# A change to a kernel

A Trainium2 kernel in Tile. Each change is traced through the code before it is run; then its result is given, and at the end why.

## The inputs

From the reference program:

~~~python
D_MODEL = 1024
BATCH = 1
SEQ = 512
DEPTH = 2
DEEPNORM_ALPHA = (2 * DEPTH) ** 0.25
DEEPNORM_BETA = (8 * DEPTH) ** -0.25
LN_EPS = 1e-5
RMS_EPS = 1e-6
NUM_BUCKETS = 32
REL_MAX_DIST = 2048
REL_HEADS = 4
GDN_HEADS = 6
GDN_DK = 128
GDN_DV = 128
GDN_CONV = 4
GDN_CHUNK = 64
GDN_QK = GDN_HEADS * GDN_DK
GDN_V = GDN_HEADS * GDN_DV
SWA_CONFIGS = ((128, 1), (512, 4), (2048, 16))
SWA_GROUPS = len(SWA_CONFIGS)
SWA_HEADS = 4
SWA_HEAD_DIM = 64
SWA_BLOCK = 128
SWA_QKV = SWA_GROUPS * SWA_HEADS * SWA_HEAD_DIM
SWA_OUT = SWA_HEADS * SWA_HEAD_DIM
DIFF_HEADS = 4
DIFF_HEAD_DIM = 64
DIFF_QK = DIFF_HEADS * 2 * DIFF_HEAD_DIM
DIFF_V = DIFF_HEADS * 2 * DIFF_HEAD_DIM
Q_BLOCK = 128
GLA_HEADS = 4
GLA_DK = 64
GLA_DV = 128
GLA_GATE_RANK = 16
GLA_GATE_TAU = 16.0
GLA_CHUNK = 64
GLA_QK = GLA_HEADS * GLA_DK
GLA_V = GLA_HEADS * GLA_DV
D_FF = 2816
FFN_CONV = 3
EVEN_SIZES = (GDN_QK, GDN_QK, GDN_V, GDN_V, GDN_HEADS, GDN_HEADS, SWA_QKV, SWA_QKV, SWA_QKV)
~~~

The reference program's inputs, by name, type and shape:

~~~text
x: float32 [1, 512, 1024]
rel_bias: float32 [32, 4]
w_in_even: float32 [1, 1024, 5388]
gdn_conv_w: float32 [1, 4, 2304]
gdn_a_log: float32 [1, 6]
gdn_dt_bias: float32 [1, 6]
gdn_norm_w: float32 [1, 128]
w_out_even: float32 [1, 1024, 1024]
w_in_odd: float32 [1, 1024, 3088]
diff_lambda: float32 [1, 4, 64]
diff_norm_w: float32 [1, 128]
gla_w_gate: float32 [1, 16, 256]
gla_b_gate: float32 [1, 256]
gla_norm_w: float32 [1, 128]
w_out_odd: float32 [1, 1024, 1024]
ffn_w_up: float32 [2, 1024, 5632]
ffn_conv_w: float32 [2, 3, 5632]
ffn_conv_b: float32 [2, 5632]
ffn_w_down: float32 [2, 2816, 1024]
ln_g: float32 [2, 2, 1024]
ln_b: float32 [2, 2, 1024]
~~~

## The kernel

This version passes the check below. Parts that the changes do not touch are left out, as marked.

~~~python
import math
from contextlib import ExitStack
import numpy as np
import concourse.bass as bass
import concourse.tile as tile
from concourse import mybir
F32 = mybir.dt.float32
F32R = mybir.dt.float32r
I32 = mybir.dt.int32
AF = mybir.ActivationFunctionType
ALU = mybir.AluOpType
AX = mybir.AxisListType
PSUM = bass.MemoryType.PSUM
P = 128
S = 512
# ... lines 16 to 58 left out
U_GG = U_D0 + 22
U_GLA = U_GG + 1
# ... lines 61 to 68 left out
ODD_SEQ = "0D12G3abcd"
# ... lines 70 to 72 left out
LEAD = 3
# ... lines 74 to 82 left out
EVEN = dict(hop=500.0, burst=900, slack=300.0, serial=True, turn=350, tables=False, urge=2, ahead=2, mean=6000, gates=5000,
            taken=500, lse=3000)
ODD = dict(hop=400.0, burst=1e9, slack=300.0, serial=False, turn=150, tables=False, urge=2, ahead=2, taken=500)
# ... lines 86 to 127 left out
class Scratch:
# ... lines 129 to 132 left out
    def room(self, own=False):
        return sum(isinstance(i, int) or not own for i in self.free)
    def get(self, name, own=False):
        n = next(j for j, i in enumerate(self.free) if isinstance(i, int) or not own)
        i = self.free.pop(n)
        if isinstance(i, int):
            x = self.pool.tile([P, S], F32, name=self.t.nm(name), tag=f"x{i}", bufs=1)
        else:
            x = i[1][:, i[0], :]
        self.of[id(x)] = (i, x)
        return x
    def put(self, *xs):
        for x in xs:
            self.free.append(self.of.pop(id(x))[0])
class Trunk:
# ... lines 148 to 158 left out
    def setup(self):
# ... lines 160 to 193 left out
        self.V, self.A = Eng(self, "DVE", nc.vector), Eng(self, "ACT", nc.scalar)
        self.G, self.T = Eng(self, "POOL", nc.gpsimd), Eng(self, "PE", nc.tensor)
        self.enter(EVEN)
        for what, a, e in START:
            if what == "x":
                hi, lo = self.xh[:, a, :], self.xl[:, a, :]
                nc.scalar.copy(out=hi, in_=self.h[:, a, :])
                nc.vector.tensor_tensor(out=lo, in0=self.h[:, a, :], in1=hi.bitcast(F32), op=ALU.subtract)
            else:
                u, w = first[what]
                self.split(u, *w, nc.scalar, nc.vector, slice(a * P, e * P))
# ... lines 205 to 211 left out
    def run(self, chain, prio=1):
        c = Chain(chain, self.clk["PE"], prio)
        self.chains.append(c)
        self.poll(self.burst)
        return c
# ... lines 217 to 226 left out
        last, before = None, t0
# ... lines 228 to 263 left out
    def until(self, ok):
        if not ok():
            self.poll()
        while not ok():
            self.step()
# ... lines 269 to 272 left out
    def fetch(self, u):
# ... lines 274 to 276 left out
        self.A.copy(out=wh, in_=raw)
        on_pool = u in POOL_SPLIT
        yield 0, "POOL" if on_pool else "DVE"
        (self.G if on_pool else self.V).tensor_tensor(out=wl, in0=raw, in1=wh.bitcast(F32), op=ALU.subtract)
        self.pre[u] = (wh, wl)
    def ask(self, u):
        if u not in self.pre and u not in self.asked:
            self.asked[u] = self.run(self.fetch(u), 2)
    def tile_of(self, u, ahead):
# ... lines 286 to 290 left out
        self.until(lambda: u in self.pre)
        w = self.pre.pop(u)
        ps = self.dps()
# ... lines 294 to 300 left out
    def by_token(self, us, n, chunk, ahead, take):
# ... lines 302 to 305 left out
        for i, u in enumerate(us):
# ... lines 307 to 311 left out
            self.until(lambda: u in self.pre)
# ... lines 313 to 341 left out
    def bias_table(self):
        X, V, G, A, T = self.X, self.V, self.G, self.A, self.T
        yield BIAS_AT
        while X.room() < 12 or X.room(True) < 5:
            yield None
        tiles = [X.get("rb", True), X.get("rp", True)]
        rb, hi, lo = tiles[0][0:33, 0:4], tiles[1][0:33, 0:4], tiles[1][0:33, 4:8]
        G.memset(rb, NEG)
        G.dma_start(rb[0:32, :], self.relb)
        hi, lo = hi.bitcast(F32R), lo.bitcast(F32R)
        tab = self.tc.dram_tile([4, L_TAB], F32, name="tab")
        parts = []
        for a in range(0, L_TAB, S):
# ... lines 355 to 358 left out
            parts.append((a, n, oh, tb))
        yield 4000
        A.copy(out=hi, in_=rb)
        V.tensor_tensor(out=lo, in0=rb, in1=hi.bitcast(F32), op=ALU.subtract)
        yield 0
        for a, n, oh, tb in parts:
            ps = self.sps("ptab")
            oh = oh.bitcast(F32R)
            T.matmul(ps[0:4, :n], lhsT=hi, rhs=oh, start=True, stop=False)
            T.matmul(ps[0:4, :n], lhsT=lo, rhs=oh, start=False, stop=True)
# ... lines 369 to 383 left out
    def unit(self, u, pool=None):
        nc = self.nc
        if u in self.asked:
            self.until(lambda: u in self.pre)
# ... lines 388 to 396 left out
        nc.tensor.matmul(ps, lhsT=wh, rhs=ah, start=first, stop=False)
        nc.tensor.matmul(ps, lhsT=wh, rhs=al, start=False, stop=False)
        nc.tensor.matmul(ps, lhsT=wl, rhs=ah, start=False, stop=last)
    def split(self, u, raw, wh, wl, A, V, w=slice(0, KD * P)):
        if u in NARROW:
            raw, lo = (x[:, w].rearrange("p (k n) -> p k n", n=P) for x in (raw, wh))
            hi = lo[:, :, 0:64]
            raw, lo = raw[:, :, 0:64], lo[:, :, 64:P]
        else:
            raw, hi, lo = raw[:, w], wh[:, w], wl[:, w]
        A.copy(out=hi, in_=raw)
        V.tensor_tensor(out=lo, in0=raw, in1=hi.bitcast(F32), op=ALU.subtract)
# ... lines 409 to 418 left out
    def sps(self, n="ps"):
# ... lines 420 to 440 left out
    def add_norm(self, gemm, idx, nxt, nh):
        nc, tc = self.nc, self.tc
        h, last, pin = self.h, not nxt, tc.keep_in_program_order
        V, G, A = nc.vector, nc.gpsimd, nc.scalar
        with tc.tile_pool(name=f"ln{idx}", bufs=1, reuse_waits="tile") as lp:
# ... lines 446 to 448 left out
            def square(ft, a, e):
                q = lp.tile([P, S], F32, name=self.nm("sq"), tag="sq", bufs=2)
# ... lines 451 to 458 left out
            def parts(x):
                hi, lo = (lp.tile([P, S], F32R, name=self.nm(i), tag="sq", bufs=2) for i in ("hi", "lo"))
                A.copy(out=hi, in_=x)
                V.tensor_tensor(out=lo, in0=x, in1=hi.bitcast(F32), op=ALU.subtract)
                return hi, lo
# ... lines 464 to 472 left out
            p1, p2 = parts(s1)
            def pilot():
# ... lines 475 to 477 left out
                A.copy(out=pil, in_=pp)
                self.logexp()
                for ft in range(4, 8):
                    V.scalar_tensor_tensor(out=h[:, ft, :], in0=h[:, ft, :], scalar=ALPHA, in1=pil,
                                           op0=ALU.mult, op1=ALU.subtract)
                for ft in range(4):
                    G.tensor_tensor(out=h[:, ft, :], in0=h[:, ft, :], in1=pil, op=ALU.subtract)
# ... lines 485 to 494 left out
            def rest(a, e, mid=None):
# ... lines 496 to 501 left out
            def stats(a, e):
# ... lines 503 to 510 left out
                V.tensor_tensor(out=rs, in0=sd, in1=rs, op=ALU.subtract)
# ... lines 512 to 514 left out
            def norm(a, e, mean, sd):
                def centre(ft):
                    V.tensor_tensor(out=h[:, ft, a:e], in0=h[:, ft, a:e], in1=mean, op=ALU.subtract)
                for ft in range(AHEAD):
                    centre(ft)
                for ft in range(8):
# ... lines 521 to 530 left out
                    if not last:
                        G.tensor_tensor(out=self.xl[:, ft, a:e], in0=hs, in1=xh.bitcast(F32), op=ALU.subtract)
# ... lines 533 to 541 left out
            rest(0, HS)
            rest(HS, S, first)
# ... lines 544 to 548 left out
    def mixed(self, o, order):
        nc = self.nc
        for k in order:
            nc.scalar.copy(out=self.xh[:, k, :], in_=o[k])
            nc.vector.tensor_tensor(out=self.xl[:, k, :], in0=o[k], in1=self.xh[:, k, :].bitcast(F32), op=ALU.subtract)
# ... lines 554 to 565 left out
    def ffn(self, layer, nxt):
        nc, tc = self.nc, self.tc
        V, G, A = nc.vector, nc.gpsimd, nc.scalar
        u0, d0 = (U_F0, U_D0) if layer == 0 else (U_F1, U_D1)
        with tc.tile_pool(name=f"ff{layer}", bufs=1) as fp:
# ... lines 571 to 573 left out
            for n, ps in enumerate(self.stream(range(u0, u0 + 2 * NF))):
# ... lines 575 to 587 left out
                else:
                    V.scalar_tensor_tensor(out=y, in0=y, scalar=b, in1=gate, op0=ALU.add, op1=ALU.mult)
                    A.copy(out=ah[:, f, :], in_=y)
                    G.tensor_tensor(out=al[:, f, :], in0=y, in1=ah[:, f, :].bitcast(F32), op=ALU.subtract)
# ... lines 592 to 607 left out
    def even(self):
        nc, tc = self.nc, self.tc
        V, A = self.V, self.A
        o = {}
        mp = tc.alloc_tile_pool(name="even", bufs=1, reuse_waits="tile")
        X = self.X = Scratch(self, mp, 43, self.h)
# ... lines 614 to 629 left out
            return range(U_Z + i, U_Z + i + 1)
        units = [U_AB] + [u for x in seq for u in of(x)]
        def tile_of(u):
            return self.tile_of(u, units[units.index(u) + 1 :][: self.plan["ahead"]])
        self.run(self.bias_chain(bg), 2)
        wa, wb = (self.pre.pop(u) for u in units[:2])
        pa, pb = self.dps(), self.dps()
        for k in range(KD + 1):
            if k < KD:
                self.narrow(pa, wa, k, self.xh[:, k, :], self.xl[:, k, :])
            if k:
                self.mm3(pb, wb, k - 1, self.xh[:, k - 1, :], self.xl[:, k - 1, :], k == 1, k == KD)
        self.clk["PE"] += 1067 * KD
        self.run(self.gates(pa, g, t1))
        heads = {}
        def lane(hds):
            for hd in hds:
                while len(heads.get(hd, ())) < 3 or "dt" not in g or X.room() < HEAD_ROOM:
                    yield None
                yield from self.gdn_head(hd, *heads[hd], g, o, t1)
        def conv(ps, y, tile_i, q, tiles):
            A.activation(out=y, in_=ps, func=AF.Copy, scale=self.p("gconv", tile_i * 4 + 3))
            for sft in (1, 2, 3):
                yield 0, "DVE"
                V.scalar_tensor_tensor(out=y[:, sft:], in0=ps[:, : S - sft], scalar=self.p("gconv", tile_i * 4 + 3 - sft),
                                       in1=y[:, sft:], op0=ALU.mult, op1=ALU.add)
            while "dt" not in g:
                yield None
            yield 0, "ACT"
            A.activation(out=q, in_=y, func=AF.Silu)
            X.put(y)
            yield self.plan["taken"]
            tiles.append(q)
        for i in range(LANES):
            self.run(lane(range(i, GH, LANES)))
        self.run(self.gdn_out(g, o))
        taken = [[], []]
        vts = [[], [], []]
        def pairs():
            for pair in range(2):
                yield from self.swa_pair(pair, taken[pair], vts, bg, o, mp, t1)
        self.run(pairs())
        def take(ps, x, d, out):
            A.copy(out=x.rearrange("p (r s) -> p r s", r=d), in_=ps.rearrange("p (s r) -> p r s", r=d))
            yield self.plan["taken"]
            out.append(x)
        def zgate(hd, ps, zs):
            A.activation(out=zs, in_=ps, func=AF.Silu)
            while "out" not in g:
                yield None
            yield 0, "DVE"
            V.tensor_tensor(out=o[hd], in0=o[hd], in1=zs, op=ALU.mult)
            X.put(zs)
        def keep_in(ps, x, out):
            A.copy(out=x, in_=ps)
            yield self.plan["taken"]
            out.append(x)
        def values(i, u):
            def chunk(x, c):
                return x.rearrange("p (s r) -> p r s", r=4)[:, c, :] if i else x[:, c * P : (c + 1) * P]
            def take_(b, ps):
                self.until(lambda: X.room() >= 1)
                self.run(keep_in(ps, X.get("vt"), vts[i]), 2)
            self.by_token(range(u, u + 2), HS, chunk, units[units.index(u) + 2 :], take_)
        for x in seq:
            u, i = of(x)[0], int(x[1])
            if x[0] == "h":
                heads[i] = []
                for j, off in enumerate((6, 0, 12)):
                    ps = pb if u + j == units[1] else tile_of(u + j)
                    self.until(lambda: X.room() >= TILE_ROOM)
                    self.run(conv(ps, X.get("cv"), off + i, X.get("qkv"), heads[i]), 2)
            elif x[0] == "q":
# ... lines 703 to 711 stand in the diff
                    self.run(take(ps, X.get("sq"), 4 if int(x[2]) else 1, taken[i]), 2)
            elif x[0] == "v":
                values(i, u)
            else:
                ps = tile_of(u)
                self.until(lambda: X.room() >= 1)
                self.run(zgate(i, ps, X.get("zs")), 2)
        self.drain()
        self.mixed(o, EVEN_ORDER)
        mp.release()
        for k in range(KD):
            nc.sync.dma_start(self.h[:, k, :], self.xt[:, k, :])
        self.out_proj(U_OE, EVEN_ORDER, 0, range(U_F0, U_F0 + 3))
    def bias_chain(self, bg):
        yield from self.bias_table()
        self.toeplitz(bg[0], O_G0, 256)
        self.toeplitz(bg[1], O_G1, P)
        self.toeplitz(bg[2], O_G2, P)
    def gates(self, ps, g, t1):
        nc, tc, X = self.nc, self.tc, self.X
        V, A, T = self.V, self.A, self.T
        R = 38
        z, t, gb, eg = X.get("z"), X.get("t"), X.get("gb"), X.get("eg")
        self.logexp()
        A.copy(out=z[0:R, :], in_=ps[64 : 64 + R, :])
        V.tensor_tensor(out=z[0:R, :], in0=ps[0:R, :], in1=z[0:R, :], op=ALU.add)
        A.activation(out=z[0:R, :], in_=z[0:R, :], func=AF.Identity, scale=self.p("gsc")[0:R], bias=self.p("gbi")[0:R])
        A.activation(out=t[0:R, :], in_=z[0:R, :], func=AF.Abs)
        A.activation(out=t[0:R, :], in_=t[0:R, :], func=AF.Exp, scale=-1.0)
        A.activation(out=t[0:R, :], in_=t[0:R, :], func=AF.Ln, bias=self.one[0:R])
        V.scalar_tensor_tensor(out=t[0:R, :], in0=z[0:R, :], scalar=0.0, in1=t[0:R, :], op0=ALU.max, op1=ALU.add)
        A.activation(out=gb[0:R, :], in_=t[0:R, :], func=AF.Exp, scale=-1.0)
        al = t1("al", 1, 1)
        A.activation(out=al[32:R], in_=self.p("alog")[32:R], func=AF.Exp)
        V.tensor_scalar(out=t[32:R, :], in0=t[32:R, :], scalar1=al[32:R], scalar2=-1.0, op0=ALU.mult, op1=ALU.mult)
        V.tensor_tensor_scan(out=gb[32:R, :], data0=self.c("scan")[32:R], data1=t[32:R, :], initial=0.0,
                             op0=ALU.mult, op1=ALU.add)
        gd = tc.dram_tile([GH, S], F32, name="gd")
        nc.scalar.dma_start(gd, gb[32:R, :])
        ge = tc.dram_tile([GH, S], F32, name="ge")
        A.activation(out=eg[32:R, :], in_=gb[32:R, :], func=AF.Exp)
        nc.scalar.dma_start(ge, eg[32:R, :])
        yield self.plan["gates"]
        pg = self.sps("pg")
        for c in range(NCH):
            T.transpose(out=pg[:, c * R : (c + 1) * R], in_=gb[0:R, c * P : (c + 1) * P], identity=self.ident[0:R, 0:R])
        gc = t1("gc", NCH * R, 1)
        A.copy(out=gc, in_=pg[:, : NCH * R])
        gcv = gc.rearrange("p (c r) -> p r c", r=R)
        egn = t1("egn", GH * NCH, 1)
        ekd = t1("ekd", GH * NCH, 1)
        egnv = egn.rearrange("p (h c) -> p h c", c=NCH)
        ekdv = ekd.rearrange("p (h c) -> p h c", c=NCH)
        A.activation(out=egnv, in_=gcv[:, 32:R, :], func=AF.Exp)
        V.tensor_scalar(out=egn, in0=egn, scalar1=-1.0, scalar2=None, op0=ALU.mult)
        X.put(z, t, gb, eg)
        dts, gams = [], []
        for hd in range(GH):
            gams.append(X.get("gam"))
            nc.scalar.dma_start(gams[hd], bass.AP(tensor=gd.tensor, offset=gd.offset + hd * S, ap=[[0, P], [1, S]]))
        yield 0
        for hd in range(GH):
            gam = gams[hd]
            V.tensor_tensor(out=ekdv[:, hd, :], in0=gam.rearrange("p (c t) -> p c t", t=P)[:, :, P - 1],
                            in1=gcv[:, 32 + hd, :], op=ALU.subtract)
            dt = X.get("dt")
            for c in range(NCH):
                V.scalar_tensor_tensor(out=dt[:, c * P : (c + 1) * P], in0=gam[:, c * P : (c + 1) * P],
                                       scalar=gcv[:, 32 + hd, c : c + 1], in1=self.c("maskT"),
                                       op0=ALU.subtract, op1=ALU.add)
            A.activation(out=dt, in_=dt, func=AF.Exp)
            X.put(gam)
            dts.append(dt)
            yield FREE
        A.activation(out=ekd, in_=ekd, func=AF.Exp)
        g.update(dt=dts, ge=ge, gcv=gcv, egnv=egnv, ekdv=ekdv)
    def gdn_head(self, hd, kt, qt, vt, g, o, t1):
        nc, X = self.nc, self.X
        V, G, A, T = self.V, self.G, self.A, self.T
# ... lines 791 to 806 left out
        A.copy(out=ktm, in_=pk)
# ... lines 808 to 820 left out
        V.tensor_tensor(out=at, in0=pqk, in1=dt, op=ALU.mult)
        yield FREE
        tt, y, u = col("tt"), col("yy"), col("uu")
        V.tensor_scalar(out=tt, in0=ss, scalar1=RMS_EPS, scalar2=None, op0=ALU.add)
        yield from self.rsqrt(tt, y, u)
        acol, rt = col("acol"), col("rt")
        V.tensor_tensor(out=acol, in0=y, in1=y, op=ALU.mult)
        V.tensor_tensor(out=acol, in0=acol, in1=gcv[:, hd, :], op=ALU.mult)
        V.tensor_tensor(out=rt, in0=tt, in1=y, op=ALU.mult)
# ... lines 830 to 835 left out
        four = [slice(32 * b, 32 * b + 32) for b in range(4)]
# ... lines 837 to 850 left out
        V.tensor_tensor(out=xt, in0=xt, in1=mb("i32"), op=ALU.add)
        V.transpose(out=xx[:, P : 2 * P], in_=xx[:, 0:P])
# ... lines 853 to 863 left out
        A.activation(out=dt, in_=qt, func=AF.Square, scale=0.128)
# ... lines 865 to 870 left out
        for l in range(4):
            py = part(self.sps("py"), 0, 32)
# ... lines 873 to 882 left out
            V.tensor_tensor(out=xt, in0=xt, in1=pz, op=ALU.subtract)
            V.transpose(out=xx[:, P : 2 * P], in_=xx[:, 0:P])
            yield 0
        py = part(self.sps("py"), 0, 32)
# ... lines 887 to 890 left out
        V.tensor_copy(out=ym[four[1]], in_=py[four[1]])
        A.copy(out=ym[four[3]], in_=py[four[3]])
        for b in range(4):
            (G.tensor_copy if b % 2 else A.copy)(out=dg(xf3, b, b), in_=xt[four[b]])
# ... lines 895 to 897 left out
        ps = self.sps("pz")
# ... lines 899 to 903 left out
        V.tensor_scalar(out=x64[four[1], :, 0:32], in0=pw[four[1]], scalar1=-1.0, scalar2=None, op0=ALU.mult)
        V.tensor_scalar(out=dg(xf3, 2, 3), in0=pz[four[2]], scalar1=-1.0, scalar2=None, op0=ALU.mult)
        A.activation(out=dg(xf3, 0, 1), in_=pz[four[0]], func=AF.Copy, scale=-1.0)
        yield 0
        py = part(self.sps("py"), 0, 64)
# ... lines 909 to 911 left out
        V.tensor_copy(out=y64, in_=py[64:128])
# ... lines 913 to 916 left out
        V.tensor_scalar(out=xf3[0:64, :, 64:128], in0=pz[0:64], scalar1=-1.0, scalar2=None, op0=ALU.mult)
        X.put(xx, x6)
        yield 0
        while X.room() < 3 or not X.room(True):
            yield None
        o[hd] = X.get("o", True)
        de, sq = X.get("de"), X.get("sq")
        st = None
        for c in range(NCH):
# ... lines 926 to 945 left out
            A.copy(out=ch(o[hd], c), in_=po)
            A.activation(out=ch(sq, c), in_=po, func=AF.Square)
            st = sn
            yield 0
        G.tensor_tensor(out=sq, in0=sq, in1=dt, op=ALU.add)
        X.put(xf, vp, kt, kd, de, at, qe)
        while X.room(True) < 2:
            yield None
        hi, lo = X.get("hi", True), X.get("lo", True)
        A.copy(out=hi.bitcast(F32R), in_=sq)
        G.tensor_tensor(out=lo.bitcast(F32R), in0=sq, in1=hi, op=ALU.subtract)
        X.put(sq)
        self.chains.append(Chain(self.gdn_mean(hd, hi, lo, g), self.clk["POOL"] + self.plan["mean"], 2))
    def rsqrt(self, x, y, u):
        V = self.V
        V.tensor_scalar(out=u.bitcast(I32), in0=x.bitcast(I32), scalar1=1, scalar2=None, op0=ALU.arith_shift_right)
        V.tensor_scalar(out=y.bitcast(I32), in0=u.bitcast(I32), scalar1=-1, scalar2=0x5F3759DF, op0=ALU.mult, op1=ALU.add)
        for _ in range(3):
            yield 0
            V.scalar_tensor_tensor(out=u, in0=y, scalar=-0.5, in1=y, op0=ALU.mult, op1=ALU.mult)
            V.tensor_tensor(out=u, in0=u, in1=x, op=ALU.mult)
            V.scalar_tensor_tensor(out=y, in0=u, scalar=1.5, in1=y, op0=ALU.add, op1=ALU.mult)
    def gdn_mean(self, hd, sq, lo, g):
        T = self.T
        pm = self.sps("pm")
        T.matmul(pm, lhsT=self.onesP, rhs=sq.bitcast(F32R), start=True, stop=False)
        T.matmul(pm, lhsT=self.onesP, rhs=lo.bitcast(F32R), start=False, stop=True)
        self.A.copy(out=g["dt"][hd], in_=pm)
        self.X.put(sq, lo)
        g.setdefault("done", []).append(hd)
        yield FREE
    def gdn_out(self, g, o):
        A, V = self.A, self.V
        while len(g.get("done", ())) < GH:
            yield None
        eps, ms = self.gdneps, g["dt"]
        V.tensor_copy(out=eps, in_=ms[g["done"][-1]][:, 0:1])
        V.memset(eps, 1.28e-4 * RMS_EPS)
        self.logexp()
        for hd in range(GH):
            A.activation(out=ms[hd], in_=ms[hd], func=AF.Ln, bias=eps)
        for hd in range(GH):
            A.activation(out=ms[hd], in_=ms[hd], func=AF.Exp, scale=-0.5)
        for hd in range(GH):
            yield FREE
            ms = g["dt"][hd]
            V.scalar_tensor_tensor(out=o[hd], in0=o[hd], scalar=self.p("gnorm"), in1=ms,
                                   op0=ALU.mult, op1=ALU.mult)
            self.X.put(ms)
        g["out"] = True
    def swa_pair(self, pair, taken, vts, bg, o, mp, t1):
        X = self.X
        V, G, A, T = self.V, self.G, self.A, self.T
        def perm(x):
            return x.rearrange("p (s r) -> p r s", r=4)
        def v2(x):
            return x.rearrange("p (r s) -> p r s", r=4)
        mx = t1("mx", 24, 2)
        sc = {}
        held = []
        for g in range(3):
            while len(taken) < 2 * g + 2 or X.room() < 5 or not self.bias:
                yield None
            q, k = taken[2 * g : 2 * g + 2]
            for hh in range(2):
                r = slice(64 * hh, 64 * hh + 64)
                hd = 2 * pair + hh
                tiles = []
                for n in range(NCH):
                    w = 256 if g == 0 and n > 0 else P
                    if n == 0 or (g == 0 and n == 2):
                        x = X.get("sc")
                        held.append(x)
                        off = 0
                    dst = x[:, off : off + w]
                    off += w
                    bias = bg[0][:, hd, 256 - w : 256] if g == 0 else bg[g][:, hd, :]
                    k0 = n * P + P - w
                    ps = self.sps("sps")
                    if g == 0:
                        m = max(0, 256 - w)
                        self.scores(ps[:, : w + m], q, k, hh, slice(n * P, (n + 1) * P), slice(k0, k0 + w + m))
                    else:
                        T.matmul(ps[:, :w], lhsT=q[r, n * P : (n + 1) * P], rhs=k[r, k0 : k0 + w], start=True, stop=True)
                    ci = hh * 12 + g * NCH + n
                    V.tensor_tensor_reduce(out=dst, in0=ps[:, :w], in1=bias, scale=0.125, scalar=-3e38,
                                           op0=ALU.add, op1=ALU.max, accum_out=mx[:, ci : ci + 1])
# ... lines 1033 to 1039 stand in the diff
            tr = t1("tr", P, 2)
            V.tensor_copy(out=tr[0:24, :], in_=pr[0:24, 0:P])
            for hh in range(2):
                G.dma_start(rw[hh : hh + 1, :], tr[12 * hh : 12 * hh + 12, :])
            yield 2500
        def combine(rw, op, out):
            V.tensor_tensor(out=rw[0:2, S : 2 * S], in0=rw[0:2, S : 2 * S], in1=rw[0:2, 2 * S : 3 * S], op=op)
            V.tensor_tensor(out=perm(out[0:2, :]), in0=perm(rw[0:2, 0:S]), in1=v2(rw[0:2, S : 2 * S]), op=op)
        yield 0
        rw = mp.tile([2, 3 * S], F32, name=self.nm("rw"), tag="rw", bufs=1)
        yield from rows(mx, rw)
        mrow = X.get("mrow")
        combine(rw, ALU.max, mrow)
        yield 0
        pm = self.sps("pmx")
        for g in range(3):
            for n in range(NCH):
                src = perm(mrow[0:2, :])[:, n, :] if g else mrow[0:2, n * P : (n + 1) * P]
                T.transpose(out=pm[:, (g * NCH + n) * 2 : (g * NCH + n) * 2 + 2], in_=src, identity=self.ident[0:2, 0:2])
        X.put(mrow)
        nm = t1("negm", 24, 2)
        V.tensor_scalar(out=nm, in0=pm[:, 0:24], scalar1=-1.0, scalar2=None, op0=ALU.mult)
        ls = t1("ls", 24, 2)
        for g in range(3):
            for hh in range(2):
                for n in range(NCH):
                    ci = (g * NCH + n) * 2 + hh
                    li = hh * 12 + g * NCH + n
                    dst, k0, w = sc[g, hh][n]
                    A.activation(out=dst, in_=dst, func=AF.Exp, bias=nm[:, ci : ci + 1], accum_out=ls[:, li : li + 1])
                yield 0 if g == 0 and hh == 1 else FREE
        po = self.sps("po")
        for g in range(3):
            while len(vts[g]) < 2:
                yield None
            pts = {}
            temps = []
            for hh in range(2):
                blocks = [(n, k0 // P + i, dst[:, i * P : (i + 1) * P]) for n in range(NCH)
                          for dst, k0, w in (sc[g, hh][n],) for i in range(w // P)]
                for a in range(0, len(blocks), 4):
                    while X.room() < 1:
                        yield None
                    pt = self.sps("pt")
                    part = blocks[a : a + 4]
                    for i, (n, kb, src) in enumerate(part):
                        T.transpose(out=pt[:, i * P : (i + 1) * P], in_=src, identity=self.ident)
                    tt = X.get("pt")
                    temps.append(tt)
                    w = len(part) * P
                    (A.copy if hh else V.tensor_copy)(out=tt[:, :w], in_=pt[:, :w])
                    for i, (n, kb, src) in enumerate(part):
                        pts.setdefault((hh, n), []).append((kb, tt[:, i * P : (i + 1) * P]))
                    yield FREE
            yield 0
            for n in range(NCH):
                for i in range(len(pts[0, n])):
                    for hh in range(2):
                        r = slice(64 * hh, 64 * hh + 64)
                        kb, src = pts[hh, n][i]
                        if g == 0:
                            dst = po[r, n * P : (n + 1) * P]
                        else:
                            dst = perm(po)[r, n, :]
                        f = kb % 2 * HS + P * pair + 64 * hh
                        T.matmul(dst, lhsT=vts[g][kb // 2][:, f : f + 64], rhs=src,
                                 start=(g == 0 and n == 0 and i == 0), stop=(g == 2 and n == NCH - 1))
                yield FREE
            X.put(*temps)
        X.put(*held)
        if pair:
            X.put(*(x for v in vts for x in v))
        rw = mp.tile([2, 3 * S], F32, name=self.nm("rw"), tag="rw", bufs=1)
        yield from rows(ls, rw)
        lrow = X.get("lrow")
        combine(rw, ALU.add, lrow)
        A.activation(out=lrow[0:2, :], in_=lrow[0:2, :], func=AF.Ln)
        A.activation(out=lrow[0:2, :], in_=lrow[0:2, :], func=AF.Exp, scale=-1.0)
        yield self.plan["lse"]
        pr = self.sps("prd")
        T.matmul(pr, lhsT=self.c("sel")[0:2], rhs=lrow[0:2, :], start=True, stop=True)
        X.put(lrow)
        while X.room() < 2 or not X.room(True):
            yield None
        rd = X.get("rd")
        A.copy(out=rd, in_=pr)
        o[6 + pair] = X.get("o", True)
        V.tensor_tensor(out=o[6 + pair], in0=po, in1=rd, op=ALU.mult)
        X.put(rd)
        yield FREE
    def odd(self):
        nc, tc = self.nc, self.tc
        V, A = self.V, self.A
        o = {}
        mp = tc.alloc_tile_pool(name="odd", bufs=1, reuse_waits="tile")
        X = self.X = Scratch(self, mp, 42)
# ... lines 1136 to 1143 left out
        V.tensor_scalar(out=wgs, in0=self.c("scan", 0, 256)[0:80], scalar1=0.0, scalar2=None, op0=ALU.mult)
        for i in (0, 32):
            A.copy(out=wgs[i : i + 16], in_=wg)
        V.tensor_tensor(out=wgs[64:80], in0=wg, in1=wgs[0:16].bitcast(F32), op=ALU.subtract)
        lp = t1("lp", 256, 1)
        nc.scalar.dma_start(lp, bass.AP(tensor=self.lamp.tensor, offset=self.lamp.offset, ap=[[0, P], [1, 256]]))
        self.toeplitz(bd, O_DIFF, S)
        l4 = lp.rearrange("p (a d) -> p a d", d=64)
        l2 = t1("l2", 4, 1)
        prod = t1("prod", 128, 1)
        prod2 = prod.rearrange("p (a d) -> p a d", d=64)
        V.tensor_tensor(out=prod2, in0=l4[:, 0:4:2, :], in1=l4[:, 1:4:2, :], op=ALU.mult)
        V.tensor_reduce(out=l2[:, 0:2], in_=prod2, op=ALU.add, axis=AX.X)
        A.activation(out=l2[:, 0:2], in_=l2[:, 0:2], func=AF.Exp)
        V.tensor_tensor(out=l2[:, 2:3], in0=l2[:, 0:1], in1=l2[:, 1:2], op=ALU.subtract)
        neglam = t1("neglam", 1, 1)
        V.tensor_scalar(out=neglam, in0=l2[:, 2:3], scalar1=LAM_INIT, scalar2=-1.0, op0=ALU.add, op1=ALU.mult)
        dnw = t1("dnw", 1, 1)
        V.tensor_scalar(out=dnw, in0=self.p("dnorm"), scalar1=1.0 - LAM_INIT, scalar2=None, op0=ALU.mult)
        ngb = t1("ngb", 2, 1)
        V.tensor_scalar(out=ngb, in0=self.p("glab", 0, 2), scalar1=-1.0, scalar2=None, op0=ALU.mult)
        units = [U_GG + i for i in range(LEAD)]
        lead = dict(zip(units, self.lead(units)))
        self.enter(ODD)
        seq = {"G": range(U_GLA + 4, U_GLA + 8), "D": range(U_DIF, U_DIF + 4)}
        for i in range(4):
            seq["0123"[i]] = range(U_DIF + 4 + 2 * i, U_DIF + 6 + 2 * i)
            seq["abcd"[i]] = range(U_R + i, U_R + i + 1)
        rest = list(range(U_GG + LEAD, U_GLA + 4)) + [u for x in ODD_SEQ for u in seq[x]]
        def tile_of(u):
            return self.tile_of(u, rest[rest.index(u) + 1 :][: self.plan["ahead"]])
        cs, qk, vts, done = [], [], {}, []
        self.run(self.gla_gates(lead[U_GG], wgs, ngb, cs))
        def keep_in(ps, x, out, scale=None):
            if scale is None:
                A.copy(out=x, in_=ps)
            else:
                A.activation(out=x, in_=ps, func=AF.Copy, scale=scale)
            out.append(x)
            yield FREE
        for i in range(4):
            u = U_GLA + i
            ps = lead[u] if u in lead else tile_of(u)
            self.run(keep_in(ps, X.get("gqk"), qk, None if i % 2 else 0.125))
            if i % 2:
                self.run(self.gla_pair(i // 2, cs, qk, vts, gm, o, t1, done))
        def values(u, key):
            vts[key] = []
            def take(c, ps):
                self.until(lambda: X.room() >= 1)
                self.run(keep_in(ps, X.get("vt"), vts[key]))
            self.by_token(range(u, u + 4), S, lambda x, c: x[:, c * P : (c + 1) * P],
                          rest[rest.index(u) + 4 :], take)
        heads = {}
        def diffs():
            for hd in range(4):
                while len(heads.get(hd, ())) < 2 or len(vts.get("D", ())) < NCH or X.room() < 6:
                    yield None
                yield from self.diff_head(hd, *heads[hd], vts["D"], bd, neglam, dnw, o, t1)
            X.put(*vts["D"])
        self.run(diffs())
        def gate(i, ps, x):
            A.activation(out=x, in_=ps, func=AF.Silu)
            while i not in done:
                yield None
            yield 0, "DVE"
            V.tensor_tensor(out=o[4 + i], in0=o[4 + i], in1=x, op=ALU.mult)
            X.put(x)
        for x in ODD_SEQ:
            u = seq[x][0]
            if x in "GD":
                values(u, x)
            elif x in "0123":
                hd = heads[int(x)] = []
                ps = tile_of(u)
# ... lines 1219 to 1226 stand in the diff
                self.run(gate("abcd".index(x), ps, X.get("rs")), 2)
        self.drain()
        self.mixed(o, ODD_ORDER)
        mp.release()
        self.out_proj(U_OO, ODD_ORDER, 2, range(U_F1, U_F1 + 3))
    def gla_gates(self, ps, wg, ngb, cs):
        X = self.X
        V, A, T = self.V, self.A, self.T
        gd, gx = X.get("gd"), X.get("gx", True)
        gs = gx.bitcast(F32R)
        V.tensor_scalar(out=gs[0:80, :], in0=self.c("scan")[0:80], scalar1=0.0, scalar2=None, op0=ALU.mult)
        A.copy(out=gd[0:16, :], in_=ps[64:80, :])
        V.tensor_tensor(out=gd[0:16, :], in0=ps[0:16, :], in1=gd[0:16, :], op=ALU.add)
        A.copy(out=gs[0:16, :], in_=gd[0:16, :])
        V.tensor_tensor(out=gs[32:48, :], in0=gd[0:16, :], in1=gx[0:16, :], op=ALU.subtract)
        A.copy(out=gs[64:80, :], in_=gd[0:16, :])
        yield 0
        for pr in range(2):
            py = self.sps("gate")
            T.matmul(py, lhsT=wg[:, pr * P : (pr + 1) * P], rhs=gs[0:80, :], start=True, stop=True)
            z, t = X.get("z"), X.get("t")
            A.activation(out=z, in_=py, func=AF.Identity, scale=-1.0, bias=ngb[:, pr : pr + 1])
            A.activation(out=t, in_=z, func=AF.Abs)
            A.activation(out=t, in_=t, func=AF.Exp, scale=-1.0)
            A.activation(out=t, in_=t, func=AF.Ln, bias=self.one)
            V.scalar_tensor_tensor(out=t, in0=z, scalar=0.0, in1=t, op0=ALU.max, op1=ALU.add)
            c = X.get("cs")
            V.tensor_tensor_scan(out=c, data0=self.c("scan"), data1=t, initial=0.0, op0=ALU.mult, op1=ALU.add)
            cs.append(c)
            X.put(z, t)
            yield FREE
        X.put(gd, gx)
    def gla_pair(self, pr, cs, qk, vts, gm, o, t1, done):
        X = self.X
        V, G, A, T = self.V, self.G, self.A, self.T
        rr = (slice(0, 64), slice(64, 128))
        def ch(x, n):
            return x[:, n * P : (n + 1) * P]
        def v3(x):
            return x.rearrange("p (c t) -> p c t", t=P)
        while len(cs) <= pr or len(qk) < 2 * pr + 2 or X.room() < 8:
            yield None
        c = cs[pr]
        q, k = qk[2 * pr : 2 * pr + 2]
        dgt = X.get("dg")
        dg = dgt.rearrange("p (c b n) -> p c b n", b=2, n=64)
        ats = [X.get("ga"), X.get("ga")]
        for hh in range(2):
            G.memset(v3(ats[hh])[64:128, :, 0:64], 0.0)
        def factors(l):
            s = 1 << (l - 1)
            nb = S // (2 * s)
            e, qq, kk = X.get("e"), X.get("qq"), X.get("kk")
            cv = c.rearrange("p (m t) -> p m t", t=2 * s)
            ref = cv[:, :, s - 1 : s].to_broadcast([P, nb, 2 * s])
            V.tensor_tensor(out=e.rearrange("p (m t) -> p m t", t=2 * s), in0=cv, in1=ref, op=ALU.subtract)
            A.activation(out=e, in_=e, func=AF.Abs)
            A.activation(out=e, in_=e, func=AF.Exp, scale=-1.0 / 16)
            yield 0
            V.tensor_tensor(out=qq, in0=q, in1=e, op=ALU.mult)
            G.tensor_tensor(out=kk, in0=k, in1=e, op=ALU.mult)
            X.put(e)
            return qq, kk
        own = t1("own", 8, 2)
        V.tensor_tensor(out=own, in0=q[:, 63::64], in1=k[:, 63::64], op=ALU.mult)
        nxt = yield from factors(1)
        for l in range(1, 8):
            qq, kk = nxt
            if l < 7:
                while X.room() < 3:
                    yield None
                nxt = yield from factors(l + 1)
            pa = self.sps("pa")
# ... lines 1300 to 1316 left out
            else:
# ... lines 1318 to 1323 left out
                for hh in range(2):
                    A.copy(out=v3(ats[hh])[0:64, :, 64:128], in_=pa3[rr[hh]])
                    for b in range(2):
                        A.copy(out=v3(ats[hh])[rr[b], :, 64 * b : 64 * b + 64], in_=dg[rr[hh], :, b, :])
                X.put(qq, kk, dgt)
                yield FREE
        while X.room() < 3:
            yield None
        e = X.get("e0")
        A.activation(out=e, in_=c, func=AF.Exp, scale=-1.0 / 16)
# ... lines 1334 to 1337 left out
        V.tensor_tensor(out=v3(c), in0=v3(c), in1=v3(c)[:, :, P - 1 : P].to_broadcast([P, NCH, P]), op=ALU.subtract)
        A.activation(out=c, in_=c, func=AF.Exp, scale=1.0 / 16)
        V.tensor_tensor(out=k, in0=c, in1=k, op=ALU.mult)
# ... lines 1341 to 1346 left out
        A.copy(out=kt[:, : 3 * P], in_=pk[:, : 3 * P])
# ... lines 1348 to 1359 left out
        for n in range(NCH - 1):
            s_ = t1("gs", P, 6)
            if n == 0:
                A.copy(out=s_, in_=ch(pt, 0))
            else:
                V.scalar_tensor_tensor(out=s_, in0=sts[-1], scalar=gl[:, n : n + 1], in1=ch(pt, n),
                                       op0=ALU.mult, op1=ALU.add)
            sts.append(s_)
        yield 0
        for hh in range(2):
            po = self.sps("po")
            for n in range(NCH):
                if n:
                    T.matmul(ch(po, n), lhsT=qe[rr[hh], n * P : (n + 1) * P], rhs=sts[n][rr[hh]], start=True, stop=False)
                T.matmul(ch(po, n), lhsT=ch(ats[hh], n), rhs=ch(vt[n], 2 * pr + hh), start=(n == 0), stop=True)
            ss = t1("gss", NCH, 4)
            for n in range(NCH):
                A.activation(out=ch(ats[hh], n), in_=ch(po, n), func=AF.Square, accum_out=ss[:, n : n + 1])
            yield 0
            yield from self.norm_out(po, ss, o, 4 + 2 * pr + hh, self.p("lnorm"), t1)
            done.append(2 * pr + hh)
        X.put(qe, *ats)
        if len(done) == 4:
            X.put(*vt)
    def diff_head(self, hd, q, k, vt, bd, neglam, dnw, o, t1):
        X = self.X
        V, A, T = self.V, self.A, self.T
        def ch(x, n):
            return x[:, n * P : (n + 1) * P]
        ob, ss = X.get("ob"), t1("dss", NCH, 2)
        ready = []
        def scores(qb):
            w = P * (qb + 1)
            off = S - w
            pr = []
            mx, ls = t1("dmx", 2, 4), t1("dls", 2, 4)
            for cc in range(2):
                ps = self.sps("dsc")
                n = max(w, 256)
                self.scores(ps[:, :n], q, k, cc, slice(qb * P, (qb + 1) * P), slice(0, n))
                x = X.get("dx")
                V.tensor_tensor_reduce(out=x[:, :w], in0=ps[:, :w], in1=bd[:, hd, off:S], scale=0.125, scalar=-3e38,
                                       op0=ALU.add, op1=ALU.max, accum_out=mx[:, cc : cc + 1])
                pr.append(x)
                yield FREE
            V.tensor_scalar(out=mx, in0=mx, scalar1=-1.0, scalar2=None, op0=ALU.mult)
            for cc in range(2):
                A.activation(out=pr[cc][:, :w], in_=pr[cc][:, :w], func=AF.Exp, bias=mx[:, cc : cc + 1],
                             accum_out=ls[:, cc : cc + 1])
            V.reciprocal(out=ls, in_=ls)
            V.tensor_scalar(out=ls[:, 1:2], in0=ls[:, 1:2], scalar1=neglam, scalar2=None, op0=ALU.mult)
            V.tensor_scalar(out=pr[1][:, :w], in0=pr[1][:, :w], scalar1=ls[:, 1:2], scalar2=None, op0=ALU.mult)
            V.scalar_tensor_tensor(out=pr[0][:, :w], in0=pr[0][:, :w], scalar=ls[:, 0:1], in1=pr[1][:, :w],
                                   op0=ALU.mult, op1=ALU.add)
            X.put(pr[1])
            ready.append(pr[0])
        def values(qb):
            w = P * (qb + 1)
            pt = self.sps("dpt")
            for kb in range(qb + 1):
                T.transpose(out=ch(pt, kb), in_=ch(ready[qb], kb), identity=self.ident)
            at = X.get("dat")
            A.copy(out=at[:, :w], in_=pt[:, :w])
            X.put(ready[qb])
            yield 0
            po = self.sps("dpo")
            for kb in range(qb + 1):
                T.matmul(po[:, 0:P], lhsT=ch(at, kb), rhs=ch(vt[kb], hd), start=(kb == 0), stop=(kb == qb))
            V.tensor_copy(out=ch(ob, qb), in_=po[:, 0:P])
            A.activation(out=at[:, 0:P], in_=po[:, 0:P], func=AF.Square, accum_out=ss[:, qb : qb + 1])
            X.put(at)
            yield FREE
        yield from scores(0)
        for qb in range(NCH):
            while X.room() < 4:
                yield None
            if qb < NCH - 1:
# ... lines 1437 to 1443 stand in the diff
        r = (slice(0, 64), slice(64, 128))
        for c in range(2):
            hi = x[c].bitcast(F32R)
            self.A.copy(out=hi[r[c]], in_=ps[r[c]])
            self.V.tensor_tensor(out=hi[r[1 - c]], in0=ps[r[c]], in1=x[c][r[c]], op=ALU.subtract)
        yield self.plan["taken"]
        out.append(x)
# ... lines 1451 to 1466 stand in the diff
        rs, u = (t1(f"n{i}", NCH, 4) for i in "yu")
        yield from self.rsqrt(ss, rs, u)
        while X.room() < 1:
            yield None
        y = X.get("on")
        for n in range(NCH):
            c = slice(n * P, (n + 1) * P)
            V.tensor_scalar(out=y[:, c], in0=po[:, c], scalar1=rs[:, n : n + 1], scalar2=None, op0=ALU.mult)
        yield 0
        pt = self.sps("ont")
        for n in range(NCH):
            c = slice(n * P, (n + 1) * P)
            self.T.transpose(out=pt[:, c], in_=y[:, c], identity=self.ident)
        X.put(y)
        o[i] = X.get("o")
        A.activation(out=o[i], in_=pt, func=AF.Copy, scale=w)
        yield FREE
def build(tc, ins, out):
    with ExitStack() as ctx:
        t = Trunk(tc, ctx, out=out, **ins)
        t.setup()
        t.even()
        t.ffn(0, range(U_GG, U_GG + LEAD))
        t.odd()
        t.ffn(1, ())
def _buckets(dist):
    d = np.maximum(dist, 1).astype(np.float32)
    large = 16 + (np.log(d / np.float32(16)) / np.float32(math.log(2048 / 16)) * np.float32(16)).astype(np.int32)
    return np.where(dist < 16, dist, np.minimum(large, 31))
def _onehot():
    rows = np.full(L_TAB, 32, np.int64)
    def put(off, n, dist, ok):
        x = np.arange(n)
        d = dist(x)
        rows[off : off + n] = np.where((d >= 0) & ok(d), _buckets(np.maximum(d, 0)), 32)
    put(O_DIFF, L_DIFF, lambda x: 511 - x, lambda d: d >= 0)
    rows_g0 = 255 - np.arange(L_G0)
    rows[O_G0 : O_G0 + L_G0] = np.where((rows_g0 >= 0) & (rows_g0 <= 128), _buckets(np.maximum(rows_g0, 0)), 32)
    d1 = 127 - np.arange(L_G1)
    rows[O_G1 : O_G1 + L_G1] = np.where(d1 >= 0, _buckets(np.maximum(4 * d1, 0)), 32)
    d2 = 127 - np.arange(L_G2)
    rows[O_G2 : O_G2 + L_G2] = np.where((d2 >= 0) & (d2 % 4 == 0), _buckets(np.maximum(4 * d2, 0)), 32)
    m = np.zeros((33, L_TAB), np.float32)
    m[rows, np.arange(L_TAB)] = 1.0
    return m
def _constants():
    c = np.zeros((P, _NCC), np.float32)
    def put(name, a):
        o, w = _CCOLS[name]
        c[: a.shape[0], o : o + w] = a
    i = np.arange(P)
    put("ident", np.eye(P))
    put("maskT", np.where(i[None, :] >= i[:, None], 0.0, NEG))
    k, n = (i % 32)[:, None], np.arange(32)[None, :]
    put("nm1", -((k % 2 == 0) & (n == k + 1)).astype(np.float32))
    put("i32", (k == n).astype(np.float32))
    put("lm", np.concatenate([((k // s % 2 == 1) & (n // s == k // s - 1)).astype(np.float32) for s in (2, 4, 8, 16)], 1))
    k, n = (i % 64)[:, None], np.arange(64)[None, :]
    put("scan", np.broadcast_to((np.arange(S) % P != 0).astype(np.float32), (P, S)))
    sel = np.zeros((2, P))
    sel[0, :64] = 1
    sel[1, 64:] = 1
    put("sel", sel)
    levels = []
    for l in range(6):
        s = 1 << l
        levels.append((n // s % 2 == 1) & (k // s == n // s - 1) | (n == k) & (k % (2 * s) == s - 1))
    own = np.zeros((P, P))
    own[:64, 63] = own[64:, 127] = 1
    od = np.concatenate([levels[0], own], 1).astype(np.float32)
    return c, np.ascontiguousarray(np.stack(levels[1:], 1).astype(np.int32)), od
def _params(a):
    m = np.zeros((P, _NP), np.float32)
    def put(name, x):
        o, w = _PCOLS[name]
        m[: x.shape[0], o : o + w] = x
# ... lines 1543 to 1647 left out
~~~

## The check

Each version is built for the chip and then run in the instruction-level simulator with its race detector on. The run must end, and the outputs must be finite and agree with the reference within bounds. A version can fail by a data race, a semaphore race, a deadlock, NaN or inf, wrong values, a read of memory that it has not written, or a refusal by the build. The simulator fills memory that was never written with NaN and refuses most reads of bytes that still belong to an earlier tile. Tile gives a tile its slot at its first write; tiles of one tag take their slots in the order in which the code first writes them, while other ready work may be reordered; a deadlock over slots is found when the kernel is built. The race detector takes semaphore waits and drains, with what follows from them, as order. Queue order serves between TensorE's matmuls and transposes, except in the row-tile case below; on another engine it does not order a compute instruction's write after an earlier compute instruction's read, whatever the distance. It also counts as data races, when nothing orders them, two engines on one PSUM bank and 32-partition quadrant, reads included; two matmuls from different row tiles of one tiling mode into one bank and quadrant; and two Pool instructions in which different Q7 cores both read or both write the same 16 partitions, the cores being counted from each operand's start partition. A wait on an engine's compute instruction covers its earlier compute instructions. Most reads of SBUF or PSUM bytes last written under another tensor's name are refused, padding included.

## Change 1, to the kernel above

~~~diff
--- before.py
+++ after.py
@@ -703,9 +703,9 @@
                 for j in range(2):
                     ps = tile_of(u + j)
                     if x[2] == "0":
-                        self.until(lambda: X.room() >= 3 and X.room(True) >= 3)
+                        self.until(lambda: X.room() >= 4 and X.room(True) >= 4)
                         parts = [X.get("sq", True), X.get("sq", True)]
-                        self.run(self.split_k(ps, parts, X.get("sq", True), taken[i]) if j else
+                        self.run(self.split_k(ps, parts, [X.get("sq", True), X.get("sq", True)], taken[i]) if j else
                                  self.split_q(ps, parts, taken[i]), 2)
                         continue
                     self.until(lambda: X.room() >= 1)
@@ -1033,7 +1033,7 @@
                     tiles.append((dst, k0, w))
                     yield FREE
                 sc[g, hh] = tiles
-            X.put(*(q + k[0] + [k[1]] if g == 0 else [q, k]))
+            X.put(*(q + k[0] + k[1] if g == 0 else [q, k]))
         def rows(cols, rw):
             pr = self.sps("rows")
             T.transpose(out=pr[0:24, 0:P], in_=cols, identity=self.ident)
@@ -1219,8 +1219,8 @@
                 self.until(lambda: X.room() >= 2)
                 self.run(self.split_q(ps, [X.get("dq"), X.get("dq")], hd))
                 ps = tile_of(u + 1)
-                self.until(lambda: X.room() >= 3)
-                self.run(self.split_k(ps, [X.get("dk"), X.get("dk")], X.get("dkl"), hd))
+                self.until(lambda: X.room() >= 4)
+                self.run(self.split_k(ps, [X.get("dk"), X.get("dk")], [X.get("dkl"), X.get("dkl")], hd))
             else:
                 ps = tile_of(u)
                 self.until(lambda: X.room() >= 1)
@@ -1437,7 +1437,7 @@
                 yield from scores(qb + 1)
             yield 0
             yield from values(qb)
-        X.put(*q, *k[0], k[1])
+        X.put(*q, *k[0], *k[1])
         yield from self.norm_out(ob, ss, o, hd, dnw, t1)
         X.put(ob)
     def split_q(self, ps, x, out):
@@ -1451,16 +1451,16 @@
     def split_k(self, ps, x, lo, out):
         r = (slice(0, 64), slice(64, 128))
         for c in range(2):
-            hi = x[c].bitcast(F32R)
-            self.A.copy(out=hi[r[c]], in_=ps[r[c]])
-            self.A.copy(out=hi[r[1 - c]], in_=ps[r[c]])
-            self.V.tensor_tensor(out=lo.bitcast(F32R)[r[c]], in0=ps[r[c]], in1=x[c][r[c]], op=ALU.subtract)
+            hi, rest = x[c].bitcast(F32R), lo[c].bitcast(F32R)
+            for i in range(2):
+                self.A.copy(out=hi[r[i]], in_=ps[r[c]])
+                self.V.tensor_tensor(out=rest[r[i]], in0=ps[r[c]], in1=x[c][r[c]], op=ALU.subtract)
         yield self.plan["taken"]
         out.append((x, lo))
     def scores(self, ps, q, k, c, qs, ks):
-        q, kh, kl, r = q[c].bitcast(F32R)[:, qs], k[0][c].bitcast(F32R), k[1].bitcast(F32R), slice(64 * c, 64 * c + 64)
+        q, kh, kl = q[c].bitcast(F32R)[:, qs], k[0][c].bitcast(F32R), k[1][c].bitcast(F32R)
         self.T.matmul(ps, lhsT=q, rhs=kh[:, ks], start=True, stop=False)
-        self.T.matmul(ps, lhsT=q[r], rhs=kl[r, ks], start=False, stop=True)
+        self.T.matmul(ps, lhsT=q, rhs=kl[:, ks], start=False, stop=True)
     def norm_out(self, po, ss, o, i, w, t1):
         X, A, V = self.X, self.A, self.V
         V.tensor_scalar(out=ss, in0=ss, scalar1=1.0 / P, scalar2=RMS_EPS, op0=ALU.mult, op1=ALU.add)
~~~

### Trace

1. The hunks, in order.
- Lines 703-711: the group-0 `split_k` call now gets two `lo` tiles, `[X.get("sq", True), X.get("sq", True)]`. The guard rises from 3 to 4.
- Line 1036: `X.put` takes `k[1]` as a list.
- Lines 1219-1223: the odd layer gets two `dkl` tiles, and the guard rises to 4.
- Line 1440: `*k[1]` is unpacked.
- `split_k`: a new `for i` loop writes both halves of `hi` and of `rest = lo[c]`, reading PSUM tile `ps`.
- `scores`: the second matmul contracts over 128 partitions instead of 64.

2. What `split_q` leaves. For `c`, `A.copy(out=hi[r[c]], in_=ps[r[c]])` writes q_hi into half c. `V.tensor_tensor(out=hi[r[1 - c]], ...)` writes q_lo into the other half. For c=0, partitions 0:64 hold q_hi and 64:128 hold q_lo. For c=1 the halves are swapped.

3. The arithmetic of `scores`. The first matmul uses `kh` with k_hi in both halves and gives q_hi·k_hi + q_lo·k_hi. The old second matmul added q_hi·k_lo over half c. The new one, with k_lo in both halves of `k[1][c]`, adds q_hi·k_lo + q_lo·k_lo. The extra term belongs to the exact product (q_hi+q_lo)(k_hi+k_lo), so the intended value is right, provided every half of `lo[c]` holds k_lo.

4. The new `split_k` loop, c=0.
- i=0: `A.copy(out=hi[r[0]], in_=ps[r[0]])` writes `x[0][0:64]`. Then `V.tensor_tensor(out=rest[r[0]], in0=ps[r[0]], in1=x[0][r[0]])` reads `x[0][0:64]`, just written.
- i=1: the copy fills `x[0][64:128]`. The subtract reads `x[0][0:64]` again and writes `lo[0][64:128]`.

Both reads follow the write at i=0, and both tiles end fully written.

5. The loop, c=1. Here `r[c]` is 64:128.
- i=0: the copy is `out=hi[r[0]]`, so it writes `x[1][0:64]`. The subtract is `out=rest[r[0]], in0=ps[r[1]], in1=x[1][r[1]]`, so it reads `x[1][64:128]`. Has anything written those partitions? The old code wrote `hi[r[c]]` first and subtracted last. The new code writes `hi[r[i]]`, and `hi[r[1]]` comes only at i=1, after this read.
- i=1: the copy writes `x[1][64:128]`, and the subtract into `lo[1][64:128]` is correct.

Dependencies follow the traced order, so the i=1 copy is held behind the i=0 read as a write after read. The read at c=1, i=0 takes all 512 columns of 64 partitions that `split_k` has not yet written, on every schedule.

6. What those bytes are. `Scratch.get` has two branches. For an integer entry it makes a fresh tile: `self.pool.tile([P, S], F32, name=self.t.nm(name), tag=f"x{i}", bufs=1)`. Otherwise it returns a view `i[1][:, i[0], :]` of a lent tensor. With `own=True`, `next(... if isinstance(i, int) or not own)` skips the lent entries. The even-layer call uses `parts = [X.get("sq", True), X.get("sq", True)]`, so `x[1]` is a fresh tile under a new name. Its first write is the copy into 0:64, which gives it its slot. Partitions 64:128 of slot `x{i}` then hold either an earlier tile's data or nothing ever written.

7. Which of the two, and does it matter? The pool has 43 slots (`Scratch(self, mp, 43, self.h)`), and `put` appends freed slots to the end of `free`. The order `seq` is among the lines left out, so the history of the slot cannot be formed. If an earlier tile of tag `x{i}` wrote those partitions, the read is of bytes under another tensor's name and is refused. If none did, it is a read of memory never written, which holds NaN. With no check on the read, that NaN would pass into `lo[1][0:64]`, then into the hh=1 scores through `rhs=kl[:, ks]`, where it meets q_lo on partitions 0:64. In both cases the first event is the read at step 5.

8. Is this path taken? `if x[2] == "0":` with `j` = 1 runs `split_k` for group 0, and `swa_pair` uses the result through `self.scores(...)` when `g == 0` for both pairs. The odd layer runs it for each of "0123" in `ODD_SEQ`. `Scratch(self, mp, 42)` is given no lent tensor there, and its tiles `dk` meet the same read four more times. The even layer comes first in `build`.

9. PSUM access in `split_k`. Each c now has two ScalarE reads and two VectorE reads of `ps[r[c]]`, alternating. The Trainium skill, "PSUM — Partial Sum Buffer", states that two engines on one bank and quadrant collide, reads included. Tile serializes such pairs within one tensor, which chains copy, subtract, copy, subtract by waits. The chain has no cycle, and the collision is closed.

10. Operand legality. The subtract has one PSUM input and one SBUF input, both starting at `r[c]`, so the rule on two SBUF inputs in different quadrants does not arise. Its output may start in the other half, the same form as `out=hi[r[1 - c]]` in `split_q`, with starts 0 and 64 over 64 partitions. The second matmul now has `lhsT` [128,128] and `rhs` [128,256 or more] from partition 0, both F32R, the shape of the first matmul. Both matmuls of the group use the full array into one bank, and the Trainium skill, "TensorE: Matmul & The Clock Gate", states that matmuls start and end in program order. `start=True` then `start=False` accumulates as intended.

11. Tile bookkeeping. Even: `q` is a list of 2, `k[0]` a list of 2, `k[1]` a list of 2, and `q + k[0] + k[1]` returns six tiles, matching 2 + 4 taken. Odd: `X.put(*q, *k[0], *k[1])` also returns six. The list literal is evaluated only when `j` is 1, so `split_q` takes no extra tile. The guards of 4 cover the four `get` calls. No tag is added, so SBUF use stays at the same slot counts.

12. Scratch pressure. Each split holds one tile more, and the guard of 4 also applies at j=0. Could the `until` loop starve? Other chains release tiles as they step: `diff_head` needs `X.room() >= 6` to start, out of 42, and frees six at its end. The emitted order shifts a little. A stall would need nearly all slots held by chains that wait on the main loop, and the exact count depends on `seq` and on `step`, which are left out. It remains a small possibility.

13. Weighing. The read of `x[1][64:128]` before its write at c=1, i=0 is certain on every schedule and falls in the first `split_k` of the even layer, on a tile that `own=True` makes fresh. It comes before any NaN or wrong value that could follow from it. A NaN report is the alternative if the slot was never used before and the read itself is let through. A stall over scratch room is possible only and ranks last. The forecast is a failure by a read of bytes not yet written under that tile's name.

Verdict before the run: it reads memory that it has not written, or goes out of bounds (chance of passing: 3 in 100).

### Result

The version read memory that it had not written, or went out of bounds.

~~~text
RuntimeError: Attempt to read data for sbuf tensor sq303_2131 (id: 225) accessed memory that's potentially conflicting with
  - ktm248_1712 (line 139, 
~~~

## Trying a fix

Step 5 found this fault and step 7 the refusal: `sq303_2131` is the "sq" tile read at c=1, i=0, and its unwritten half still belongs to `ktm248_1712`. The message is cut after "line 139". Half c of `x[c]` must be written first; reordering `i` also covers the odd layer.

~~~diff
--- before.py
+++ after.py
@@ -1453,5 +1453,5 @@
         for c in range(2):
             hi, rest = x[c].bitcast(F32R), lo[c].bitcast(F32R)
-            for i in range(2):
+            for i in (c, 1 - c):
                 self.A.copy(out=hi[r[i]], in_=ps[r[c]])
                 self.V.tensor_tensor(out=rest[r[i]], in0=ps[r[c]], in1=x[c][r[c]], op=ALU.subtract)
~~~

With `i` equal to c first, the copy writes `x[c][r[c]]` before either subtract reads it, and all halves of both tiles are still filled. The added q_lo·k_lo term keeps the values correct. The remaining risk is the extra scratch tile per split: a guard could starve, or an unguarded `X.get` could find no free slot in the pools of 43 and 42. The guards and the return of six tiles make that less likely. Chance of passing: 83 in 100.

The patched version passed the check.

The pass confirms that `for i in (c, 1 - c)` removes the refused read, and that the guards and 43 and 42 scratch slots suffice in this build; the patched version was not run on a chip. The patch cures the fault and keeps the whole change, with no wait added for its own sake. The odd layer's tiles go through the same `split_k`, so no other place needs mending.

## Why change 1 failed

The deciding rule is the check's: most reads of SBUF or PSUM bytes last written under another tensor's name are refused, this one included. The message names no instruction, so the subtract as reader rests on the code. The passing kernel wrote `hi[r[c]]` before its subtract, which protected the same read.

By the code a chip would be harmed too (not run): `lo[1][0:64]` would hold k minus stale data, and the second matmul of `scores` multiplies it with q_lo and adds it to the scores.

The trace in hindsight. Step 5 decided it, and step 6 tied the read to a fresh `sq` tile. The message settles the doubt of step 7: the slot held an earlier tile's bytes. The stall raised in step 12 rested on the left-out `seq` and `step`; the patched version has the same guards and tile counts and ran to the end. The operand and PSUM checks of steps 9 and 10 cover instructions that the patched version keeps, and the check accepted them.

To carry over. When two unrolled copies into the halves of a tile are folded into a loop that also holds a read of one fixed half, run the first trip for every value of the outer index and check that the half being read was written before that read.
